# A change to a kernel

A Trainium2 kernel in raw Bass. Each change is traced through the code before it is run; then its result is given, and at the end why.

## The inputs

From the reference program:

~~~python
D_MODEL = 1024
BATCH = 1
SEQ = 256
DEPTH = 1
LRU_WIDTH = 1024
LRU_HEADS = 16
LRU_HEAD_DIM = LRU_WIDTH // LRU_HEADS
LRU_CONV = 4
LRU_C = 8.0
HYENA_WIDTH = 1024
HYENA_ORDER = 2
HYENA_CONV = 3
FILTER_EMB = 33
FILTER_BANDS = (FILTER_EMB - 1) // 2
FILTER_HIDDEN = 64
DECAY_FAST = 0.3
DECAY_SLOW = 1.5
DECAY_TARGET = 1e-2
N_BRANCHES = 2
IN_COLS = 2 * LRU_WIDTH + (HYENA_ORDER + 1) * HYENA_WIDTH + N_BRANCHES * D_MODEL
N_EXPERTS = 16
CAPACITY_FACTOR = 2
D_FF_EXPERT = 2 * D_MODEL
EPS = 1e-6
DEPTH_2 = 2
CHUNK = 64
N_MEM = 256
HEAD_DIM = 64
A_HEADS = 6
A_WIDTH = A_HEADS * HEAD_DIM
A_DECAY_LORA = 32
A_ICLR_LORA = 32
A_VRES_LORA = 32
A_GATE_LORA = 64
A_GN_EPS = 64e-5
A_PROJ = 3 * A_WIDTH + A_DECAY_LORA + A_ICLR_LORA + A_GATE_LORA
B_HEADS = 6
B_WIDTH = B_HEADS * HEAD_DIM
B_PREV_CHUNKS = 8
B_BAND = (B_PREV_CHUNKS + 1) * CHUNK
REL_MAX = 256
N_REL = CHUNK - 1 + REL_MAX + 1
C_GROUPS = 4
C_GROUP_DIM = 64
C_WIDTH = C_GROUPS * C_GROUP_DIM
X_HEADS = 4
def setup_inputs(seed=0):
    out = dict(first_inputs(seed))
    for name, value in second_inputs(seed + 1).items():
        if name != "x":
            out[name + "_2"] = value
    return out
def setup_inputs(seed=0):
    import zlib
    import numpy as np
    out = dict(_drawn_inputs(seed))
    spreads = {}
    factors = {'g_mix': 3.905,
     'lru_b_r': 8.0,
     'lru_b_i': 8.0,
     'conv_b_b': 8.0,
     'filt_b1': 5.806,
     'filt_b2': 2.816,
     'filt_freq': 8.0,
     'g_ffn': 3.399,
     'g_final': 4.459,
     'a_k_k_2': 8.0,
     'a_gn_b_2': 6.207,
     'b_q_gain_2': 5.756,
     'b_k_gain_2': 5.164,
     'norm_cross_2': 4.269,
     'norm_mem_2': 2.908,
     'x_q_gain_2': 4.378,
     'x_k_gain_2': 4.433}
    for name, (base, spread) in spreads.items():
        noise = np.random.default_rng([zlib.crc32(name.encode()), seed]).standard_normal(out[name].shape)
        drawn = base * np.exp(spread * noise) if base else spread * noise
        out[name] = __import__('jax').numpy.asarray(drawn.astype(out[name].dtype))
    for name, factor in factors.items():
        out[name] = (out[name] * factor).astype(out[name].dtype)
    return out
~~~

## The kernel

This version passes the check below. Parts that the changes do not touch are left out, as marked.

~~~python
import math
from contextlib import ExitStack
import numpy as np
import concourse.bass as bass
from concourse import mybir
F32 = mybir.dt.float32
F32R = mybir.dt.float32r
ALU = mybir.AluOpType
ACT = mybir.ActivationFunctionType
AXX = mybir.AxisListType.X
P = 128
T = 256
TT = T // P
D = 1024
KD = D // P
SLOT = 2048
RING = 4
ERING = 16
# ... lines 19 to 35 left out
    cols, at = {}, 0
# ... lines 37 to 51 left out
    cols, at = {}, 0
# ... lines 53 to 58 left out
def constants():
# ... lines 60 to 63 left out
    def put(name, a):
        c[:, cols[name]:cols[name] + a.shape[1]] = a
# ... lines 66 to 73 left out
    put("up32", ((i6 // CH == j6 // CH) & (j6 > i6)) * 1.0)
    put("ident64", (i6 == j6) * 1.0)
    put("iota", np.ones((P, 1)) * np.arange(1, CAP + 1)[None, :])
    put("chunk", (i // CH == np.arange(4)[None, :]) * 1.0)
    t = np.arange(T)[None, :]
    put("reset", np.ones((P, 1)) * (t % CH != 0))
    wins = np.array([[2, 8], [4, 16]])
    inv = np.zeros((P, 2, T))
    for half in range(2):
        for tile in range(2):
            inv[64 * half:64 * half + 64, tile] = 1.0 / np.minimum(t + 1, wins[half, tile])
# ... lines 85 to 98 stand in the diff
    f = np.linspace(1e-4, 15, 16, dtype=f4)[None, :]
    z = np.concatenate([tt, np.cos(w * f), -np.sin(w * f)], axis=-1)
    lo, hi = math.log(1e-2) / 1.5, math.log(1e-2) / 0.3
    deltas = np.abs(np.linspace(lo, hi, D, dtype=f4))[None, :]
    return {"consts": c, "dft": dft.astype(f4), "zT": np.ascontiguousarray(z.T.astype(f4)), "deltas": deltas.astype(f4)}
def stream_plan():
# ... lines 105 to 108 left out
    for part in ("w_a_out", "w_b_out", "w_o"):
        plan += [(part, i, part, i) for i in range(4)]
    moe = len(plan)
    after = []
# ... lines 113 to 127 left out
class Banks:
    def __init__(self, plan, banks, sems):
        self.banks, self.sems, self.reader, self.count, self.at = banks, sems, [], [], {}
# ... lines 131 to 139 left out
    def was_read(self, eng, key):
        g = self.at[key]
        eng.wait_ge(self.sems[self.reader[g]], self.count[g])
# ... lines 143 to 182 left out
        for half in range(2):
# ... lines 184 to 186 left out
        for half in range(2):
            for m in range(4):
                add("act", "spec_k", n, half, m)
        for half in range(2):
# ... lines 191 to 198 left out
    for tt in range(TT):
# ... lines 200 to 234 left out
        for tt in range(TT):
# ... lines 236 to 264 left out
def program(nc, A, out):
    ctx = ExitStack()
    with ctx:
# ... lines 268 to 274 left out
        def S(name):
            if name not in sems:
                sems[name] = ctx.enter_context(nc.semaphore(name))
            return sems[name]
# ... lines 279 to 284 left out
        sq = sb("sq", [P, KD, T])
# ... lines 286 to 291 left out
        hx, h_hi, h_lo = shared("hx", 2 * KD * T, [("h_hi", [P, KD, T]), ("h_lo", [P, KD, T])])
        h = sq
        SCR = 96 * 256
        scr, halves = shared("scr", SCR, [("halves", [P, 2 * KD * T])])
        ctx.enter_context(nc.sbuf_tensor("scr_rest", [P, SCR - 2 * KD * T], F32))
        psd = [ctx.enter_context(nc.psum_tensor(f"psd{i}", [P, 512], F32)) for i in range(4)]
        psx = [ctx.enter_context(nc.psum_tensor(f"psx{i}", [P, 512], F32)) for i in range(4)]
        def at(kib, *shape, parts=P):
            n = math.prod(shape)
            v = scr[0:parts, int(kib * 256):int(kib * 256) + n]
            assert kib * 256 + n <= SCR
            names = " ".join("abcd"[:len(shape)])
            return v if len(shape) == 1 else v.rearrange(
                f"p ({names}) -> p {names}", **{k: s for k, s in zip("abcd", shape)})
        def pc(name, i=0, lo=0, hi=P):
            return par[lo:hi, PCOL[name] + i:PCOL[name] + i + 1]
        def cst(name, n):
            return con[:, CCOL[name]:CCOL[name] + n]
        ident, ones, bones = cst("ident", P), cst("ones", P), cst("bones", P)
        eps_col = con[:, CCOL["eps"]:CCOL["eps"] + 1]
        gneps_col = con[:, CCOL["gneps"]:CCOL["gneps"] + 1]
        plan, MOE, after = stream_plan()
# ... lines 314 to 331 left out
        XB = Banks(small_plan(), psx, x_read)
# ... lines 333 to 337 left out
        def x_ready(eng, *key):
            eng.wait_ge(x_done, XB.at[key] + 1)
            return XB.bank(key)
# ... lines 341 to 359 left out
        def m2(bank):
            return bank[:, :].rearrange("p (m t) -> p m t", m=2)
# ... lines 362 to 367 left out
        def x_made(eng, part, l, i):
            if part == "g_final":
                eng.wait_ge(h_ready, 4 * NORMS.index(part) + i + 1)
            elif part in ("moe_acc", "ffn1", "ffn2"):
                XB.was_read(eng, (part, i) if l is None else (part, l, i))
            else:
                DB.was_read(eng, (part if l is None else (part, l), i))
        def hx_at(kib, *shape):
            n = math.prod(shape)
            names = " ".join("abcd"[:len(shape)])
            return hx[:, int(kib * 256):int(kib * 256) + n].rearrange(
                f"p ({names}) -> p {names}", **{k: s for k, s in zip("abcd", shape)})
# ... lines 380 to 388 stand in the diff
        weighted, PT, xs = at(12, TT, 4, CAP), at(13, T), at(14, KD, CAP)
        aff, lg, slots = at(15, TT, 16), at(15.25, TT, 16), at(15.5, TT, 16)
        sg_e, act_e, actT, ye = at(16, 512), at(18, 512), at(20, 4, P), at(22, 2, 512)
        wk, msk, slotT, ones16 = (at(26 + i, T, parts=16) for i in range(4))
        top8 = at(30, 8, parts=16)
        wr = v_first[:, 0, 0:KD * EXPERTS].rearrange("p (k e) -> p k e", k=KD)
        mem, mem_sq, rmem = at(40, KD, T), at(22, 2, 2, T), at(31, T)
        mem_n, kv_w = (x, sq), at(32, SLOT)
# ... lines 397 to 405 left out
        MATS = {n: [at(63 + 1.5 * (2 * i + p), HP, P) for p in range(2)] for i, n in enumerate(
# ... lines 407 to 432 left out
        def _(pe):
            act_halves = (h_hi, h_lo)
            def done(ins):
                ins.then_inc(x_done, 1)
# ... lines 437 to 469 left out
            def dense(key, rhs=act_halves, g=None, ready=None):
                b = m2(DB.claim(pe, key))
                w = cut(slot_of(key), k=KD)
                by_piece = g is not None or ready is not None
                tiles = [(m, k) for k in range(KD) for m in range(2)] if by_piece else [
                    (m, k) for m in range(2) for k in range(KD)]
                for m, k in tiles:
                    if g is not None and m == 0 and k % 2 == 0:
                        pe.wait_ge(h_ready, 4 * NORMS.index(g) + k // 2 + 1)
                    if ready and m == 0 and k % 2 == 0:
                        pe.wait_ge(S(ready[0]), ready[1] + k // 2 + 1)
                    if m == 0 and k == KD // 2:
                        rest_cut(slot_of(key))
                    c = slice(m * P, (m + 1) * P)
                    first = (m, k) == (0, 0) if by_piece else k == 0
                    mm = three(b[:, m, :], [v[:, k, c] for v in w], [v[:, k, :] for v in rhs],
                               first, k == KD - 1, skip_group_check=by_piece)
                mm.then_inc(slots_done, 1)
            def ffn(which, l):
                for f in range(FSTEPS + 1):
# ... lines 490 to 495 left out
                    if f:
# ... lines 497 to 514 left out
                        else:
                            rest_cut(n)
                            for dt in range(KD):
                                for i in range(2):
                                    mm = down(i, dt)
                                if dt % 2:
                                    done(mm)
# ... lines 522 to 525 left out
            for i in range(4):
                dense(("a_x", i), g="g_mix" if i == 0 else None)
            def conv_turn(part, i):
                DB.was_read(pe, ("hy_" + part, i))
                b = XB.claim(pe, ("hy_tr", part, i))
# ... lines 531 to 537 stand in the diff
                dense(("hy_" + part, i))
                if n:
                    conv_turn(*turns[n - 1])
            dense(("hy_x2", 0))
            conv_turn(*turns[-1])
            for i in range(1, 4):
                dense(("hy_x2", i))
# ... lines 545 to 557 left out
            for i in range(2):
                dense(("gates", i))
            lru_gates(1)
            for i in range(2, 8):
                dense(("gates", i))
            dense(("w_a_out", 0), ready=("lru_out", 0))
            b = XB.claim(pe, ("filt", 0))
            pe.wait_ge(S("filt_in"), 64)
            done(pe.matmul(b[0:64, 0:T], filt_w[0:33, 0:64], zT, start=True, stop=True))
            dense(("w_a_out", 1))
# ... lines 568 to 574 stand in the diff
            for n in range(2):
                pe.wait_ge(S(f"w3_in{n}"), 16)
# ... lines 577 to 594 stand in the diff
                    for f in range(2):
                        for im in range(2):
                            b = XB.claim(pe, ("spec_u", n, half, f, im))
                            m = 2 * im + f
                            for tt in range(TT):
                                mm = pe.matmul(b[:, :], fwd[:, tt, m * P:(m + 1) * P],
                                               v_tok[:, tt, half * 512:(half + 1) * 512],
# ... lines 602 to 624 stand in the diff
            for i in range(2):
                mm = pe.matmul(b[:, 0:T], ones, mem_sq[:, 0, i, :], start=(i == 0), stop=(i == 1))
            done(mm)
# ... lines 628 to 658 left out
            turn = psd[0][:, :].rearrange("p (b n) -> p b n", b=4)
# ... lines 660 to 730 left out
            for l in range(LAYERS):
# ... lines 732 to 820 left out
                def turned(tt, names):
                    for x_ in names:
                        src = {"a": al, "b": be, "k": kt, "v": ts[:, 6:9, :]}[x_]
# ... lines 824 to 849 left out
                for tt in range(TT):
# ... lines 851 to 876 left out
                    mats("P2", "AT", mat("A"), wait=after("A", "AT"))
# ... lines 878 to 1022 left out
        def _(act):
            def read(ins):
                ins.then_inc(x_read["act"], 1)
            def copy(o, i):
                return act.activation(o, i, ACT.Copy)
# ... lines 1028 to 1035 left out
            def cut_act(src, hi, ready=None):
# ... lines 1037 to 1039 left out
                else:
                    act.wait_ge(S("act_made"), pieces[0] - ffn_pieces[0])
                copy(hi, src).then_inc(S("act_hi_cut"), 1)
            ffn_pieces = [0]
            def cut_acts(src, hi, pieces_=range(4), mid=None):
                for i in pieces_:
                    two = slice(2 * i, 2 * i + 2)
                    cut_act(src[:, two, :], hi[:, two, :])
                if mid:
                    mid()
            def norm(g, part=None, l=None, src=None, hi=h_hi, each=None, between=None, before_cut=None, mid=None):
                q = NORMS.index(g)
                src = x if src is None else src
# ... lines 1053 to 1069 left out
            def scaled_hi(g, i, hi):
                pieces[0] += 1
                ffn_pieces[0] += 1
                for k in (2 * i, 2 * i + 1):
                    ins = act.activation(hi[:, k, :], x[:, k, :], ACT.Copy, scale=pc(g, k))
                ins.then_inc(S("act_hi_cut"), 1)
# ... lines 1076 to 1111 left out
            def lru(d, first, second):
                if d:
                    act.wait_ge(S("lru_scan"), 1)
                for kind, (dst, bias) in enumerate(((lr, "lru_b_r"), (li, "lru_b_i"))):
                    for i in range(4):
                        b = m2(x_ready(act, "lru", d, kind, i))
                        for m in range(2):
                            c = 2 * i + m
                            ins = act.activation(dst[:, c, :], b[:, m, :], ACT.Sigmoid, bias=pc(bias, 8 * d + c))
# ... lines 1121 to 1146 left out
                gates(i)
            cut_acts(le, h_hi)
            cut_ahead(cutter, ("gates", 7))
# ... lines 1150 to 1156 stand in the diff
                               scale=con[:, CCOL["negt"] + tt:CCOL["negt"] + tt + 1])
                act.drain()
# ... lines 1159 to 1167 stand in the diff
                cut_acts(gated, mn_hi, (i,))
            norm("g_ffn", "w_o", hi=None, each=lambda i: cut_ahead(cutter, ("w_o", i)))
            b = x_ready(act, "norm_mem")
            read(act.activation(rmem, b[:, 0:T], ACT.Sqrt, bias=eps_col, scale=1.0 / D))
# ... lines 1172 to 1180 left out
            def expert(pair, e, keys):
# ... lines 1182 to 1185 left out
                    copy(actT[:, :, :], psd[0][:, :].rearrange("p (b n) -> p b n", b=4)).then_inc(S("actT"), 1)
# ... lines 1187 to 1190 left out
                    copy(kv_st, psd[0][:, :]).then_inc(S("kv_read"), 1)
                    act.wait_ge(slots_done, PAIR * pair + first + ESLOTS)
                    copy(ye[:, 0, :], psd[2][:, :]).then_inc(S("ye_ready"), 1)
# ... lines 1194 to 1207 left out
            for l in range(LAYERS):
# ... lines 1209 to 1247 left out
                for m in range(2):
                    ins = act.activation(ycat[:, 6 + m, :], b[:, m, :], ACT.Copy, scale=pc(f"c_pool_scale{l}", m))
                read(ins)
                act.wait_ge(S("kk_raw"), l + 1)
                act.activation(sq[:, 0:3, :], kk, ACT.Square).then_inc(S("kk_sq"), 1)
# ... lines 1253 to 1257 left out
                for kind, (dst, bias) in enumerate(((rt, "a_w0"), (aa, "a_a0"), (gg, None))):
                    for i in range(2):
                        b = m2(x_ready(act, "lora", l, kind, i))
                        for m in range(2 if i == 0 else 1):
                            j = 2 * i + m
                            ins = copy(dst[:, j, :], b[:, m, :]) if bias is None else act.activation(
                                dst[:, j, :], b[:, m, :], ACT.Sigmoid, bias=pc(f"{bias}{l}", j))
                        read(ins)
                if l:
                    b = x_ready(act, "vdown", l)
                    read(copy(vtmp, b[0:32, 0:T]))
                    for i in range(2):
                        b = m2(x_ready(act, "vup", l, i))
                        for m in range(2 if i == 0 else 1):
                            j = 2 * i + m
                            ins = act.activation(yy[:, j, :], b[:, m, :], ACT.Sigmoid, bias=pc("a_v0", j))
# ... lines 1274 to 1307 left out
                act.activation(sq[:, 0:3, :], yy, ACT.Square).then_inc(S("yc_sq"), 1)
# ... lines 1309 to 1339 left out
        def _(dve):
            def read(ins):
                ins.then_inc(x_read["dve"], 1)
            def dread(ins):
                ins.then_inc(d_read["dve"], 1)
            def tt_(o, a, b, op):
                return dve.tensor_tensor(o, a, b, op)
            def cut_weights(j, n):
                words = KD * P if n in half_slot else SLOT
                for half in range(2):
                    dve.wait_ge(hi_cut, 2 * j + half + 1)
                    c = slice(half * words // 2, (half + 1) * words // 2)
                    tt_(w_lo[j % 2][:, c], ring[n % RING][:, c], w_hi[j % 2][:, c].bitcast(F32),
                        ALU.subtract).then_inc(lo_cut, 1)
# ... lines 1354 to 1359 left out
            def low(src, hi, lo, i, flag):
                two = slice(2 * i, 2 * i + 2)
                cut_act(src[:, two, :], hi[:, two, :], lo[:, two, :]).then_inc(S(flag), 1)
            def cut_acts(src, flag=None, pieces_=range(4)):
                dve.drain().then_inc(S("act_made"), len(pieces_))
                for i in pieces_:
                    two = slice(2 * i, 2 * i + 2)
                    cut_act(src[:, two, :], h_hi[:, two, :], h_lo[:, two, :])
                if flag:
                    dve.drain().then_inc(S(flag), 1)
            def norm(g, dst=None, src=None, halves_=(h_hi, h_lo), before_cut=None, mid=None):
                src = x if src is None else src
# ... lines 1372 to 1374 left out
                dst = h if dst is None else dst
                if before_cut:
                    before_cut()
                for i in range(5):
                    if i < 4:
                        for k in (2 * i, 2 * i + 1):
                            ins = dve.scalar_tensor_tensor(out=dst[:, k, :], in0=src[:, k, :], scalar=pc(g, k),
                                                           in1=rstd[:, :], op0=ALU.mult, op1=ALU.mult)
                        ins.then_inc(S("act_made") if halves_ else h_ready, 1)
                    if i and halves_:
                        two = slice(2 * i - 2, 2 * i)
                        cut_act(dst[:, two, :], *(v[:, two, :] for v in halves_)).then_inc(h_ready, 1)
                if mid:
                    mid()
            def scaled_low(g, i, hi, lo):
                pieces[0] += 1
                dve.wait_ge(S("act_hi_cut"), pieces[0])
                for k in (2 * i, 2 * i + 1):
                    ins = dve.scalar_tensor_tensor(out=lo[:, k, :], in0=x[:, k, :], scalar=pc(g, k),
                                                   in1=hi[:, k, :].bitcast(F32), op0=ALU.mult, op1=ALU.subtract)
                ins.then_inc(h_ready, 1)
# ... lines 1396 to 1463 left out
            def conv(b, dst, taps, centre, w, bias):
                b = m2(b)
                order = [centre] + [j for j in range(taps) if j != centre]
                for j in order:
                    o = j - centre
                    for m in range(2):
                        if o == 0:
                            ins = dve.tensor_scalar(dst[m], b[:, m, :], w(j, m), bias(m), ALU.mult, ALU.add)
                        else:
                            a0, a1 = max(0, -o), T - max(0, o)
                            ins = dve.scalar_tensor_tensor(out=dst[m][:, a0:a1], in0=b[:, m, a0 + o:a1 + o],
# ... lines 1475 to 1484 left out
            for part, base in (("v", 0), ("x1", 8), ("x2", 16)):
                for i in range(4):
                    cut_ahead(cutter, ("hy_" + part, i))
                    b = d_ready(dve, ("hy_" + part, i))
                    if part == "x2":
                        dst = [x2[:, 2 * i + m, :] for m in range(2)]
                    else:
                        dst = [sq[:, 2 * (i % 2) + m, :] for m in range(2)]
# ... lines 1493 to 1526 left out
            for i in range(4):
                two = slice(2 * i, 2 * i + 2)
                tt_(le[:, two, :], le[:, two, :], ga[:, two, :], ALU.mult).then_inc(S("act_made"), 1)
            cut_ahead(cutter, ("gates", 6))
            for i in range(4):
                low(le, h_hi, h_lo, i, "lru_out")
            cut_ahead(cutter, ("gates", 7))
            def gate_a(i):
                cut_ahead(cutter, ("w_a_out", i))
                b = m2(d_ready(dve, ("w_a_out", i)))
                dread(tt_(gated[:, 2 * i:2 * i + 2, :], b, gs[:, 2 * i:2 * i + 2, :], ALU.mult))
# ... lines 1538 to 1546 stand in the diff
                dve.drain()
                dve.tensor_scalar(k, k, L2, None, ALU.subtract)
                dve.drain()
                for part in (TWO_PI_HI, TWO_PI_LO):
                    dve.scalar_tensor_tensor(out=v, in0=k, scalar=-part, in1=v, op0=ALU.mult, op1=ALU.add)
                    dve.drain()
                dve.tensor_scalar(v, v, 3.1415925, -3.1415925, ALU.min, ALU.max)
# ... lines 1554 to 1584 stand in the diff
                        ui = x_ready(dve, "spec_u", n, half, f, 1)
                        tt_(f0, ui[:, :], ki, ALU.mult)
                        read(tt_(f1, ui[:, :], kr, ALU.mult))
# ... lines 1588 to 1604 stand in the diff
                two = slice(2 * i, 2 * i + 2)
                dread(tt_(sq[:, two, :], b, gs[:, KD + 2 * i:KD + 2 * i + 2, :], ALU.mult))
                dve.drain()
                tt_(gated[:, two, :], gated[:, two, :], sq[:, two, :], ALU.add).then_inc(S("act_made"), 1)
                low(gated, mn_hi, mn_lo, i, "merged")
            for i in range(4):
                cut_ahead(cutter, ("w_o", i))
                b = m2(d_ready(dve, ("w_o", i)))
                two = slice(2 * i, 2 * i + 2)
# ... lines 1614 to 1686 left out
            for l in range(LAYERS):
# ... lines 1688 to 1776 left out
                for dst, a_, b_ in ((be, aa, e2), (kt, k_, e2), (rt, r_, e1)):
                    tt_(dst[:, :, :], a_, b_, ALU.mult).then_inc(S("rw_scaled"), 1)
# ... lines 1779 to 1781 left out
                def masked(tt, name, n=64):
                    for p in range(2):
                        b = tri(x_ready(dve, name, l, tt, p), n)
                        for dst, mk in {"A": (("Aoff", "off32"), ("A", "low16")), "AT": (("AT", "up16"),),
                                        "BT": (("BT", "up32"),), "CT": (("CT", "upi32"),),
                                        "DT": (("DT", "upi32"),)}[name]:
                            ins = tt_(MATS[dst][p], b, mask(mk, n), ALU.mult)
# ... lines 1789 to 1884 left out
                for hd in range(4):
                    b = x_ready(dve, "xatt", l, hd)
                    read(dve.tensor_copy(xo[:, 2 * hd:2 * hd + 2, :], m2(b)))
                    dve.drain().then_inc(S("act_made"), 1)
# ... lines 1889 to 1897 left out
        def _(pool):
            def load(dst, src, flag):
                pool.dma_start(dst, src).then_inc(S(flag), 16)
            def sum_squares(g):
                s, q = squares_of.get(g, sq), 4 * NORMS.index(g)
# ... lines 1903 to 1908 left out
                pool.drain().then_inc(squares_summed, 1)
            d_ready(pool, ("a_x", 0))
            load(bd[:, :, :, :], A["lru_bd"].rearrange("p (s c n) -> p s c n", s=4, c=KD), "bd_in")
# ... lines 1912 to 1928 stand in the diff
            for i in range(4):
                two = mem[:, 2 * i:2 * i + 2, :]
# ... lines 1931 to 1944 left out
            for l in range(LAYERS):
# ... lines 1946 to 1958 left out
                src, start = up, 0
                for step, dst in ((1, wa), (2, wb), (4, wa), (8, wb)):
# ... lines 1961 to 1968 left out
                    src = dst
# ... lines 1970 to 1994 left out
        def _(sp):
            def slot(n, src, words=SLOT):
                if n >= RING:
                    sp.wait_ge(lo_cut, 2 * (n - RING + 1))
                sp.dma_start(ring[n % RING][:, 0:words], src).then_inc(land[n % RING], 16)
            sp.dma_start(x[:, :, :], A["xT"].rearrange("(k p) t -> p k t", p=P)).then_inc(S("x_in"), 16)
            sp.dma_start(con[:, :], A["consts"]).then_inc(S("con_in"), 16)
            sp.dma_start(par[:, :], A["params"]).then_inc(S("par_in"), 16)
            for n, (_, _, name, i) in enumerate(plan):
                slot(n, A[name][i])
            def expert_slot(s, pair):
                e8, t = 16 * pair + 8 * (s // ESLOTS), s % ESLOTS
                dst = e_ring[s % ERING]
                if t < 16:
                    src = A["w_gate" if t < 8 else "w_up"][bass.ds(e8 + t % 8, 1), :, :]
                    src = src.rearrange("a p c -> (a p) c")
                else:
                    src = A["w_down"][bass.ds(e8 + t - 16, 1), :, :, :].rearrange("a i p c -> p (a i) c")
                    dst = dst.rearrange("p (i c) -> p i c", i=2)
# ... lines 2014 to 2020 stand in the diff
                    sp.wait_ge(lo_cut, 2 * (MOE - RING + s - ERING_RING + 1))
                elif s == ERING_CUT:
                    sp.wait_ge(slots_done, MOE - 1)
                elif s == ERING_CUT + 2:
                    sp.wait_ge(slots_done, MOE)
                expert_slot(s, 0)
            def kv_slot(l, j):
                sp.dma_start(kv_w, A["x_wkv"][l, bass.ds(j, 1), :, :].rearrange("a p c -> (a p) c")).then_inc(
                    S("kv_w_landed"), 16)
            kv_slot(0, 0)
            with sp.Fori(0, EXPERTS // 2 - 1) as pair:
                for s in range(ERING, PAIR + ERING):
                    sp.wait_ge(slots_done, PAIR * pair + (MOE + s - ERING + 1))
                    expert_slot(s, pair)
                    if s == 16 + ERING - 1:
                        sp.wait_ge(S("kv_made"), 2 * pair + 1)
                        kv_slot(1, pair)
                    if s == ESLOTS + 16 + ERING - 1:
                        sp.wait_ge(S("kv_made"), 2 * pair + 2)
                        kv_slot(0, pair + 1)
            for s in range(ERING, PAIR):
                sp.wait_ge(slots_done, PAIR * (EXPERTS // 2 - 1) + MOE + s - ERING + 1)
                expert_slot(s, EXPERTS // 2 - 1)
                if s == 16 + ERING - 1:
                    sp.wait_ge(S("kv_made"), EXPERTS - 1)
                    kv_slot(1, EXPERTS // 2 - 1)
            for m, (_, _, name, (l, i)) in enumerate(after):
                n = AFTER + m
                if m < RING:
                    sp.wait_ge(slots_done, FREE + ERING_RING + m + 1)
                else:
                    sp.wait_ge(lo_cut, 2 * (dense_at[n - RING] + 1))
                src, words = A[name][l, i], SLOT
                dst = ring[n % RING][:, :]
                if name.endswith("_wo") and name.startswith("ffn"):
                    src = src.rearrange("i p c -> p i c")
                    dst = dst.rearrange("p (i c) -> p i c", i=2)
                elif name == "mix_in" and i == 10:
                    src, dst = src[:, 0:KD * P], dst[:, 0:KD * P]
                sp.dma_start(dst, src).then_inc(land[n % RING], 16)
            x_made(sp, "ffn2", LAYERS - 1, 3)
            sp.dma_start(out.rearrange("(k p) t -> p k t", p=P), x[:, :, :]).then_inc(S("out_stored"), 16)
            sp.wait_ge(S("out_stored"), 16)
def kernel(**inputs):
# ... lines 2065 to 2088 left out
    bd = np.zeros((2, 64, 2, 2, KD, 2, 64), np.float32)
    pw = np.zeros((LAYERS, 2, 64, 2, 2, 64), np.float32)
    for half in range(2):
        for kind, name in enumerate(("lru_w_r", "lru_w_i")):
            w = a[name][0].reshape(2, KD, 2, 64, 64)[:, :, half]
            bd[half, :, :, kind, :, half, :] = w.transpose(2, 0, 1, 3)
        pw[:, half, :, :, half, :] = a["c_pool_w_2"].reshape(LAYERS, 2, 2, 64, 64)[:, :, half].transpose(0, 2, 1, 3)
    i, j = np.arange(T)[:, None], np.arange(T)[None, :]
    rel = a["b_rel_bias_2"][:, :, np.clip(i - j, -63, 256) + 63]
    rel = np.where((i // 64 >= j // 64)[None, None], rel, np.float32(-1e30))
    rel = np.concatenate([rel[:, :, 0:P, 0:P], rel[:, :, P:T, :]], axis=3).transpose(0, 2, 1, 3)
    feed = {
# ... lines 2101 to 2108 stand in the diff
        "mix_in": np.stack([np.concatenate(
            [tiles(w[:, 0:2560]), np.pad(w[:, 2560:].reshape(KD, P, P).transpose(1, 0, 2).reshape(1, P, KD * P),
                                         ((0, 0), (0, 0), (0, SLOT - KD * P)))]) for w in a["w_in_2"]]),
        "mix_out": np.stack([tiles(w) for w in a["w_out_2"]]),
        "x_wkv": np.stack([tiles(w) for w in a["x_wkv_2"]]),
        "x_wq": np.stack([tiles(w) for w in a["x_wq_2"]]),
        "x_wo": np.stack([tiles(w) for w in a["x_wo_2"]]),
        "rel_bias": rel.reshape(LAYERS, P, 6 * 384), "pool_w": pw.reshape(LAYERS, P, 2 * P),
        "lora_up": np.concatenate([a["a_w_up_2"], a["a_a_up_2"], a["a_g_up_2"]], axis=1),
# ... lines 2118 to 2124 left out
    A, arrays = {}, {}
    for name, v in feed.items():
        arrays[f"in_{name}"] = np.ascontiguousarray(v)
        A[name] = nc.dram_tensor(f"in_{name}", v.shape, F32, kind="ExternalInput").ap()
# ... lines 2129 to 2132 left out
~~~

## The check

Each version is built for the chip and then run in the instruction-level simulator with its race detector on. The run must end, and the outputs must be finite and agree with the reference within bounds. A version can fail by a data race, a semaphore race, a deadlock, NaN or inf, wrong values, a read of memory that it has not written, or a refusal by the build. The simulator fills memory that was never written with NaN and refuses most reads of bytes that still belong to an earlier tile. The race detector takes semaphore waits and drains, with what follows from them, as order. Queue order serves between TensorE's matmuls and transposes, except in the row-tile case below; on another engine it does not order a compute instruction's write after an earlier compute instruction's read, whatever the distance. It also counts as data races, when nothing orders them, two engines on one PSUM bank and 32-partition quadrant, reads included; two matmuls from different row tiles of one tiling mode into one bank and quadrant; and two Pool instructions in which different Q7 cores both read or both write the same 16 partitions, the cores being counted from each operand's start partition. A wait on an engine's compute instruction covers its earlier compute instructions. Most reads of SBUF or PSUM bytes last written under another tensor's name are refused, padding included.

## Change 1, to the kernel above

~~~diff
--- before.py
+++ after.py
@@ -85,14 +85,14 @@
     put("invcnt", inv.reshape(P, 512))
     put("eps", np.full((P, 1), EPS))
     put("gneps", np.full((P, 1), GN_EPS))
-    put("negt", -(i + P * np.arange(2)[None, :]) / (T - 1.0))
-    m = np.arange(T, dtype=np.float64)
-    th = np.pi * (2 * m + 1) / (2 * T)
-    ang = np.arange(T)[:, None] * th[None, :]
-    fwd = np.concatenate([np.cos(ang), -np.sin(ang)], axis=1)
-    inv = np.concatenate([np.cos(ang).T, -np.sin(ang).T], axis=0) / T
-    dft = np.concatenate([fwd.reshape(2, P, 2 * T).transpose(1, 0, 2).reshape(P, 4 * T),
-                          inv.reshape(4, P, T).transpose(1, 0, 2).reshape(P, 4 * T)], axis=1)
+    put("negt", -(2 * i + np.arange(2)[None, :]) / (T - 1.0))
+    th = np.pi * (2 * np.arange(P, dtype=np.float64) + 1) / (2 * T)
+    t = 2 * np.arange(P)[:, None] + np.arange(2)[None, :]
+    cos, sin = np.cos(t[:, :, None] * th), np.sin(t[:, :, None] * th)
+    sign = np.array([1.0, -1.0])[None, :, None]
+    fwd = np.stack([cos, sign * cos, -sin, -sign * sin], axis=2)
+    inv = np.stack([cos, -sin], axis=2).transpose(3, 1, 2, 0) / T
+    dft = np.concatenate([fwd.reshape(P, 4 * T), inv.reshape(P, 2 * T)], axis=1)
     f4 = np.float32
     tt = np.linspace(0.0, 1.0, T, dtype=f4)[:, None]
     w = f4(2.0 * math.pi / T) * np.arange(T, dtype=f4)[:, None]
@@ -380,9 +380,12 @@
         xa, ga, gs = at(0, 8, T), at(8, 8, T), at(16, 16, T)
         v_tok, x1_tok, x2 = at(32, TT, D), at(40, TT, D), at(48, 8, T)
         bd, lr, li, le, lh = at(56, 4, 8, P), at(72, 8, T), at(80, 8, T), at(88, 8, T), sq
-        w3h, decay, taps_s, taps_d = at(56, 2, 2, 512, parts=64), at(64, TT, D), hx_at(0, TT, D), hx_at(8, TT, D)
-        spec_k, spec_y = at(72, 4, D), hx_at(0, 4, D)
-        fwd, inv = at(0, TT, 2 * T), at(4, 4, T)
+        w3h, bias_row, decay = at(56, 2, 512), at(60, D, parts=1), at(64, TT, D)
+        taps_of = [hx_at(8 * half, 2, TT, 512) for half in range(2)]
+        folds = [[hx_at(8 * half, TT, 2, 512) for half in range(2)], [at(64, TT, 2, 512), at(40, TT, 2, 512)]]
+        spec_k, k_parts, spec_y = at(72, 4, D), at(8, 4, 512), at(16, 4, 512)
+        taps_f = [sq[:, 4:8, :].rearrange("p (d a) t -> p d (a t)", d=2), at(20, 2, 512)]
+        fwd, inv = at(0, TT, 2 * T), at(4, TT, 2, P)
         filt_w, zT = rstd, at(72, T, parts=33)
         gated = at(88, 8, T)
         h_tok, onehot = at(0, TT, D), at(8, TT, EXPERTS, CAP)
@@ -531,7 +534,7 @@
                 for tt in range(TT):
                     for m in range(2):
                         mm = pe.transpose(b[:, (2 * tt + m) * P:(2 * tt + m + 1) * P],
-                                          sq[:, 2 * (i % 2) + m, tt * P:(tt + 1) * P], ident)
+                                          sq[:, 2 * (i % 2) + m, tt::TT], ident)
                 done(mm)
             turns = [(part, i) for part in ("v", "x1") for i in range(4)]
             for n, (part, i) in enumerate(turns):
@@ -568,7 +571,7 @@
             dense(("w_a_out", 2))
             pe.wait_ge(S("filt_sin"), 1)
             b = XB.claim(pe, ("filt", 1))
-            done(pe.matmul(b[0:64, 0:T], filt_w[0:64, 64:128], sq[0:64, 1, :], start=True, stop=True))
+            done(pe.matmul(b[:, 0:T], filt_w[0:64, 64:192], sq[0:64, 1, :], start=True, stop=True))
             dense(("w_a_out", 3))
             pe.wait_ge(S("filt_sin"), 2)
             pe.wait_ge(S("dft_in"), 16)
@@ -577,18 +580,17 @@
                 for half in range(2):
                     for tt in range(TT):
                         for d in range(2):
+                            r = slice(64 * d, 64 * d + 64)
                             b = XB.claim(pe, ("taps", n, half, tt, d))
-                            done(pe.matmul(b[:, :], sq[0:64, 2, tt * P:(tt + 1) * P], w3h[:, d, half, :],
-                                           start=True, stop=True))
+                            done(pe.matmul(b[:, :], sq[r, 2, tt::TT], w3h[r, half, :], start=True, stop=True))
                 for half in range(2):
-                    pe.wait_ge(S("taps_ready"), 2 * n + half + 1)
+                    pe.wait_ge(S("taps_s"), 4 * n + 2 * half + 2)
+                    pe.wait_ge(S("taps_d"), 4 * n + 2 * half + 2)
                     for m in range(4):
-                        src = taps_s if m < 2 else taps_d
+                        im, tt = divmod(m, 2)
                         b = XB.claim(pe, ("spec_k", n, half, m))
-                        for tt in range(TT):
-                            mm = pe.matmul(b[:, :], fwd[:, tt, m * P:(m + 1) * P],
-                                           src[:, tt, half * 512:(half + 1) * 512], start=(tt == 0), stop=(tt == 1))
-                        done(mm)
+                        done(pe.matmul(b[:, :], fwd[:, tt, 2 * im * P:(2 * im + 1) * P], taps_of[half][:, im, tt, :],
+                                       start=True, stop=True))
                 for half in range(2):
                     if n:
                         pe.wait_ge(S("z_tok"), 2 * half + 2)
@@ -602,23 +604,24 @@
                                                start=(tt == 0), stop=(tt == 1))
                             done(mm)
                 for i in range(4):
-                    if i % 2 == 0:
-                        pe.wait_ge(S("spec_y"), 4 * n + i + 2)
+                    half, j = divmod(i, 2)
+                    if j == 0:
+                        pe.wait_ge(S("spec_y"), 2 * n + half + 1)
+                    y = folds[n][half]
                     b = XB.claim(pe, ("inv", n, i))
                     if n == 0:
-                        tt, half = i % 2, i // 2
-                        for m in range(4):
-                            mm = pe.matmul(b[:, :], inv[:, m, tt * P:(tt + 1) * P],
-                                           spec_y[:, m, half * 512:(half + 1) * 512], start=(m == 0), stop=(m == 3))
+                        for c in range(2):
+                            mm = pe.matmul(b[:, :], inv[:, j, c, :], y[:, j, c, :], start=(c == 0), stop=(c == 1))
                     else:
-                        for c in range(2):
-                            for m in range(4):
-                                mm = pe.matmul(m2(b)[:, c, :], spec_y[:, m, (2 * i + c) * P:(2 * i + c + 1) * P],
-                                               inv[:, m, :], start=(m == 0), stop=(m == 3))
+                        for ch in range(2):
+                            col = (2 * j + ch) * P
+                            for tt in range(TT):
+                                for c in range(2):
+                                    mm = pe.matmul(m2(b)[:, ch, tt * P:(tt + 1) * P], y[:, tt, c, col:col + P],
+                                                   inv[:, tt, c, :], start=(c == 0), stop=(c == 1))
                     done(mm)
-            pe.wait_ge(S("z_cut"), 1)
             for i in range(4):
-                dense(("w_b_out", i))
+                dense(("w_b_out", i), ready=None if i else ("z_cut", 0))
             then_norm("w_o", "g_ffn", ("merged", 0), (mn_hi, mn_lo))
             b = XB.claim(pe, ("norm_mem",))
             pe.wait_ge(S("mem_squared"), 1)
@@ -1150,7 +1153,8 @@
             for i in range(2):
                 cut_ahead(cutter, ("w_a_out", 2 * i))
                 act.wait_ge(S("filt_red"), i + 1)
-                act.activation(sq[0:64, 1 + i, :], sq[0:64, 1 + i, :], ACT.Sin).then_inc(S("filt_sin"), 1)
+                v = sq[0:64 * (i + 1), 1 + i, :]
+                act.activation(v, v, ACT.Sin).then_inc(S("filt_sin"), 1)
             cut_ahead(cutter, ("w_a_out", 3))
             for tt in (0, 1):
                 act.activation(decay[:, tt, :], decay[:, 1, :], ACT.Exp,
@@ -1159,9 +1163,13 @@
             act.drain().then_inc(S("decay"), 1)
             for n in range(2):
                 for half in range(2):
+                    if n or half:
+                        act.wait_ge(S("spec_k"), 2 * n + half)
                     for m in range(4):
                         b = x_ready(act, "spec_k", n, half, m)
-                        read(copy(spec_k[:, m, half * 512:(half + 1) * 512], b[:, :]))
+                        ins = copy(k_parts[:, m, :], b[:, :])
+                        read(ins)
+                    act.drain().then_inc(S("k_parts"), 1)
             cut_acts(x2, h_hi)
             for i in range(4):
                 cut_ahead(cutter, ("w_b_out", i))
@@ -1538,9 +1546,10 @@
             DB.was_read(dve, ("gates", 7))
             for i in range(2):
                 gate_a(2 * i)
-                b = x_ready(dve, "filt", i)[0:64, 0:T]
-                v, k = sq[0:64, 1 + i, :], sq[0:64, 3, :]
-                read(dve.tensor_scalar(v, b, pc(f"filt_b{i + 1}", 0, 0, 64), pc("filt_freq", i, 0, 64),
+                r = 64 * (i + 1)
+                b = x_ready(dve, "filt", i)[0:r, 0:T]
+                v, k = sq[0:r, 1 + i, :], sq[0:r, 3, :]
+                read(dve.tensor_scalar(v, b, pc(f"filt_b{i + 1}", 0, 0, r), pc("filt_freq", i, 0, r),
                                        ALU.add, ALU.mult))
                 dve.drain()
                 dve.tensor_scalar(k, v, 1 / (2 * math.pi), L2, ALU.mult, ALU.add)
@@ -1554,31 +1563,33 @@
                 dve.drain().then_inc(S("filt_red"), 1)
                 gate_a(2 * i + 1)
             dve.wait_ge(S("decay"), 1)
-            bias_row = at(8, 2, D, parts=1)
-            f0, f1 = (sq[:, i:i + 2, :].rearrange("p a t -> p (a t)") for i in (4, 6))
-            dve.wait_ge(S("bias_in"), 16)
+            f0, f1 = taps_f[0][:, 0, :], taps_f[0][:, 1, :]
             for n in range(2):
+                dve.wait_ge(S(f"bias_in{n}"), 16)
                 for half in range(2):
                     cs = slice(half * 512, (half + 1) * 512)
                     for tt in range(TT):
-                        for d, dst in ((0, f0), (1, f1)):
+                        turn = 4 * n + 2 * half + tt
+                        f = taps_f[tt]
+                        if turn > 1:
+                            dve.wait_ge(S("taps_d"), turn - 1)
+                        for d in range(2):
                             b = x_ready(dve, "taps", n, half, tt, d)
-                            read(tt_(dst, b[:, :], decay[:, tt, cs], ALU.mult))
+                            read(tt_(f[:, d, :], b[:, :], decay[:, tt, cs], ALU.mult))
                         dve.drain()
                         if tt == 0:
-                            dve.memset(f1[0:1, :], 0.0)
-                            tt_(f0[0:1, :], f0[0:1, :], bias_row[:, n, cs], ALU.add)
+                            dve.memset(f[0:1, 1, :], 0.0)
+                            tt_(f[0:1, 0, :], f[0:1, 0, :], bias_row[:, cs], ALU.add)
                             dve.drain()
-                        tt_(taps_s[:, tt, cs], f0, f1, ALU.add)
-                        tt_(taps_d[:, tt, cs], f0, f1, ALU.subtract)
-                        dve.drain()
-                    dve.drain().then_inc(S("taps_ready"), 1)
+                        dve.drain().then_inc(S("taps_f"), 1)
+                        tt_(taps_of[half][:, 0, tt, :], f[:, 0, :], f[:, 1, :], ALU.add).then_inc(S("taps_s"), 1)
+                dve.wait_ge(S("taps_d"), 4 * n + 4)
                 for half in range(2):
-                    XB.was_read(dve, ("spec_k", n, half, 3))
                     cs = slice(half * 512, (half + 1) * 512)
+                    dve.wait_ge(S("spec_k"), 2 * n + half + 1)
                     for f in range(2):
                         kr, ki = spec_k[:, f, cs], spec_k[:, 2 + f, cs]
-                        yr, yi = spec_y[:, f, cs], spec_y[:, 2 + f, cs]
+                        yr, yi = spec_y[:, f, :], spec_y[:, 2 + f, :]
                         ur = x_ready(dve, "spec_u", n, half, f, 0)
                         tt_(yr, ur[:, :], kr, ALU.mult)
                         read(tt_(yi, ur[:, :], ki, ALU.mult))
@@ -1588,17 +1599,24 @@
                         dve.drain()
                         tt_(yr, yr, f0, ALU.subtract)
                         tt_(yi, yi, f1, ALU.add)
-                        dve.drain().then_inc(S("spec_y"), 1)
+                        dve.drain()
+                    for tt, op in enumerate((ALU.add, ALU.subtract)):
+                        ins = tt_(folds[n][half][:, tt, :, :], spec_y[:, 0:3:2, :], spec_y[:, 1:4:2, :], op)
+                    dve.drain().then_inc(S("spec_y"), 1)
                 for i in range(4):
                     b = x_ready(dve, "inv", n, i)
                     if n == 0:
                         tt, cs = i % 2, slice((i // 2) * 512, (i // 2 + 1) * 512)
                         read(tt_(v_tok[:, tt, cs], b[:, :], x1_tok[:, tt, cs], ALU.mult))
+                        if i % 2:
+                            dve.drain().then_inc(S("z_tok"), 2)
                     else:
-                        read(tt_(x2[:, 2 * i:2 * i + 2, :], m2(b), x2[:, 2 * i:2 * i + 2, :], ALU.mult))
-                    if n == 0 and i % 2:
-                        dve.drain().then_inc(S("z_tok"), 2)
-            cut_acts(x2, "z_cut")
+                        z = x2[:, 2 * i:2 * i + 2, :].rearrange("p c (n t) -> p c t n", t=TT)
+                        read(tt_(z, m2(b).rearrange("p c (t n) -> p c t n", t=TT), z, ALU.mult))
+                        dve.drain().then_inc(S("act_made"), 1)
+                        if i:
+                            low(x2, h_hi, h_lo, i - 1, "z_cut")
+            low(x2, h_hi, h_lo, 3, "z_cut")
             for i in range(4):
                 cut_ahead(cutter, ("w_b_out", i))
                 b = m2(d_ready(dve, ("w_b_out", i)))
@@ -1912,17 +1930,40 @@
             pool.wait_ge(S("lru_scan"), 2)
             load(zT, A["zT"], "filt_in")
             load(filt_w[0:33, 0:64], A["filt_w1"], "filt_in")
-            load(filt_w[0:64, 64:128], A["filt_w2"], "filt_in")
+            load(filt_w[0:64, 64:192], A["filt_w2"], "filt_in")
             load(decay[:, 1, :], A["deltas"].broadcast_to([P, D]), "filt_in")
-            load(at(0, 8 * T), A["dft"], "dft_in")
+            load(at(0, 6 * T), A["dft"], "dft_in")
             pool.wait_ge(S("lru_out"), 4)
-            load(at(8, 2 * D, parts=1), A["filt_bias"], "bias_in")
-            w3 = A["filt_w3"].rearrange("i (n d h c) -> n i d h c", n=2, d=2, h=2)
-            load(w3h[:, :, :, :], w3[0], "w3_in0")
-            x_ready(pool, "taps", 0, 1, 1, 1)
-            load(w3h[:, :, :, :], w3[1], "w3_in1")
+            def filter_of(n):
+                load(bias_row, A["filt_bias"][:, n * D:(n + 1) * D], f"bias_in{n}")
+                load(w3h[:, :, :], A["filt_w3"][n].rearrange("p (h c) -> p h c", h=2), f"w3_in{n}")
+            def differences(n):
+                for half in range(2):
+                    for tt in range(TT):
+                        pool.wait_ge(S("taps_f"), 4 * n + 2 * half + tt + 1)
+                        f = taps_f[tt]
+                        pool.tensor_tensor(taps_of[half][:, 1, tt, :], f[:, 0, :], f[:, 1, :], ALU.subtract).then_inc(
+                            S("taps_d"), 1)
+            def k_folds(n):
+                for half in range(2):
+                    pool.wait_ge(S("k_parts"), 2 * n + half + 1)
+                    if n:
+                        pool.wait_ge(S("spec_y"), half + 1)
+                    cs = slice(half * 512, (half + 1) * 512)
+                    for f, op in enumerate((ALU.add, ALU.subtract)):
+                        pool.tensor_tensor(spec_k[:, f:3 + f:2, cs], k_parts[:, 0:3:2, :], k_parts[:, 1:4:2, :], op)
+                    pool.drain().then_inc(S("spec_k"), 1)
+            filter_of(0)
+            differences(0)
+            XB.was_read(pool, ("taps", 0, 1, 1, 1))
+            pool.wait_ge(S("taps_s"), 4)
+            filter_of(1)
+            k_folds(0)
+            differences(1)
+            k_folds(1)
             pool.wait_ge(S("z_tok"), 4)
             load(wr, A["w_router"].rearrange("(k p) e -> p k e", p=P), "wr_in")
+            pool.wait_ge(S("z_cut"), 4)
             load(mem[:, :, :], A["memT"].rearrange("(k p) t -> p k t", p=P), "mem_in")
             DB.was_read(pool, ("w_b_out", 3))
             pool.wait_ge(S("mem_in"), 16)
@@ -2014,7 +2055,7 @@
                 sp.dma_start(dst, src).then_inc(e_land[s % ERING], 16)
             for s in range(ERING):
                 if s == ERING_SCR:
-                    sp.wait_ge(S("z_cut"), 1)
+                    sp.wait_ge(S("z_cut"), 4)
                 elif s == ERING_SCR + 5:
                     sp.wait_ge(S("merged"), 4)
                 elif ERING_RING <= s < ERING_RING + RING:
@@ -2101,8 +2142,9 @@
         "xT": a["x"][0].T, "memT": a["mem_2"][0].T, "params": params,
         "w_in": tiles(a["w_in"][0]), "w_a_out": tiles(a["w_a_out"][0]), "w_b_out": tiles(a["w_b_out"][0]),
         "w_o": tiles(a["w_o"][0]),
-        "lru_bd": bd.reshape(P, -1), "filt_w1": a["filt_w1"][0], "filt_w2": a["filt_w2"][0],
-        "filt_w3": a["filt_w3"][0], "filt_bias": a["filt_bias"].reshape(1, 2 * D),
+        "lru_bd": bd.reshape(P, -1), "filt_w1": a["filt_w1"][0],
+        "filt_w2": np.concatenate([a["filt_w2"][0]] * 2, axis=1),
+        "filt_w3": a["filt_w3"][0].reshape(64, 2, 2, D).transpose(1, 2, 0, 3).reshape(2, P, D), "filt_bias": a["filt_bias"].reshape(1, 2 * D),
         "w_router": a["w_router"][0],
         "w_gate": a["w_gate"].reshape(EXPERTS * KD, P, FE), "w_up": a["w_up"].reshape(EXPERTS * KD, P, FE),
         "w_down": a["w_down"].reshape(EXPERTS * 8, 2, P, D),
~~~

### Trace

1. Hunks in order.
   - constants: `negt` becomes 2i+tt; `dft` shrinks to 6T columns (folded frequencies).
   - Views: `w3h` 56–60 KiB, `bias_row` 60–64, `k_parts` 8–16, `spec_y` 16–24, `taps_f[1]` 20–24, `taps_f[0]` in `sq[:, 4:8]`, `taps_of` and `folds[0]` in `hx`, `folds[1]` at 64–72 and 40–48.
   - PE: stride-2 transposes, a 128-row second filter layer, taps from two 64-row tiles, single-matmul `spec_k`, new `inv`, and a piecewise `w_b_out` start.
   - ACT: `Sin` on 128 rows; copies into `k_parts`; semaphore `k_parts`.
   - DVE: alternating taps buffers, `taps_f`, `taps_s`, spectrum folds, `z_cut` counted to 4.
   - Pool: `filter_of`, `differences`, `k_folds`, a `z_cut` wait before `mem`.
   - SP waits for `z_cut` 4. Host: `filt_w2` doubled, `filt_w3` restacked.

2. Is the folded transform right? `fwd` blocks are cos, sign·cos, −sin, −sign·sin: angles θ and θ+π. For m in 0..127 the second set is conjugate to old indices 255..128, so all 256 real-signal frequencies are present. The inverse for even t adds low and high, and for odd t subtracts. `folds` does add for tt=0 and subtract for tt=1 on rows 0,2 and 1,3. Sizes: `fwd` is 128×1024 and `inv` 128×512, together 6T=1536, landing at 0–4 and 4–6 KiB. The math holds.

3. Do the kernel halves agree? PE m=2·im+tt puts the even and odd partials into `k_parts[:, m]`. Pool reads rows 0,2 and 1,3, and writes `spec_k[:, f:3+f:2, cs]`: rows 0,2 by add, rows 1,3 by subtract. DVE reads `kr = spec_k[:, f]` and `ki = spec_k[:, 2 + f]`, which matches low and high for f=0 and 1.

4. Is token order consistent? `tt::TT` in the transposes and in the taps gives token 2n+tt; `negt` matches, and t=0 is still partition 0 of tt=0. In the last `inv`, i=3 gives half 1, j=1, so channels 6 and 7; `"p c (n t) -> p c t n"` puts the result back in natural order in `x2`. Consistent.

5. Second filter layer. `filt_w[0:64, 64:192]` yields 128 outputs, and host `filt_w3` after `transpose(1, 2, 0, 3)` puts direction d at partitions 64d. But `pc("filt_b2", 0, 0, r)` and `pc("filt_freq", 1, 0, r)` now read partitions 64–127 of `par`. The packing of `params` stands in left-out lines, which the diff does not alter. If those rows were zero, the second direction would be wrong; nothing printed says so. This stays open.

6. Row tiles: taps d=0 and d=1 use rows 0–63 and 64–127. Each has its own `XB.claim` over four `psx` banks, so adjacent ones are in different banks. A bank returning to use has been read by DVE, which already waited on the earlier matmul.

7. Taps buffers, by turn. Turns 0 and 1 fill both buffers without a wait; turn 2 waits `taps_d` ≥1, turn 3 ≥2, turn 7 ≥6: the Pool read two turns earlier. DVE's own earlier read is separated by the intervening turn's `dve.drain()`. The bias row and the memset sit between drains. Pool waits `taps_f` per turn, after the drain.

8. Does `spec_y` (rows 2 and 3 are 20–24 KiB) overwrite `taps_f[1]` while it is being read? Pool's reads close with `dve.wait_ge(S("taps_d"), 4 * n + 4)`. DVE's own last `taps_s` add has no drain after it. For n=0, `spec_k` ≥1 follows Pool's `taps_s` ≥4. For n=1, `spec_k` ≥3 only implies `taps_s` ≥7. However, `ur = x_ready(...)` comes before the first `spec_y` write, and PE reaches `spec_u` only after its half-1 waits for `taps_s` and `taps_d` ≥8. The add is covered.

9. `hx` reuse. `folds[0][half]` overwrites `taps_of[half]` after `spec_k` ≥half+1, which follows ACT's wait on that half's four PE matmuls. The n=1 taps begin after all `inv` 0 banks are ready, so PE has finished with `folds[0]`. In n=1 the folds leave `hx`, so ACT and DVE may cut `x2` into `h_hi` and `h_lo` during `inv` 1: PE's last `hx` reads were `spec_k`, earlier in its queue. PE then reads bytes written under those names.

10. `folds[1]`: 64–72 was `decay`, last read in turn 7 before later drains (half 0's spectrum steps drain before folding). 40–48 was `x1_tok`, last read in `inv` 0, followed by the `z_tok` drain. Pool's `mem` load into 40–48 waits `z_cut` ≥4, which follows DVE's reading of the last `inv` bank, so PE has read `folds[1]`.

11. `k_parts` and `spec_k` handshakes. ACT waits `spec_k` 1, 2, 3 before overwriting `k_parts`. Pool waits `k_parts` 1..4, and for n=1 `spec_y` 1, 2, so DVE has finished with the old half. Both drain before incrementing. `bias_row` and `w3h` are reloaded after `taps_s` ≥4 and `XB.was_read` of the last taps. The old `spec_y` counts were per f; now one per half, and PE waits 1, 2, 3, 4.

12. Deadlock? n=0: Pool finishes four differences, then loads, then `k_folds(0)`; ACT's half-1 copies need only the first fold. PE's `spec_k` claims wait on DVE in half 0 and on ACT in half 1, and DVE waits on Pool: no cycle. n=1: taps wait `w3_in1`, loaded before `k_folds(0)`; `differences(1)` all precede `k_folds(1)`, and PE needs them first too. DVE's turn 4 needs `taps_d` ≥3, already met.

13. The `x2` cut: each `inv` step drains and adds 1 to `act_made`, ACT's four `cut_act` calls take them in turn, and `low` follows one piece behind. The total is four, as the former drain gave. PE's first `w_b_out` waits `z_cut` 1..4 at k=0, 2, 4, 6. `low` follows the high cut through left-out lines; its use for `lru_out` has the same form.

14. Operands: Pool touches only SBUF, every new Pool tensor op starts at partition 0, matmul outputs are at most 512 fp32, and one bank. As the Trainium skill's PSUM page has it, a later first matmul clears accumulate bits but keeps data, so the four sequential groups of `inv` 1 in one bank keep finished results.

15. Weighing: no printed line gives a fault. The riskiest new access is `spec_y` over `taps_f[1]` in n=1, closed by `ur = x_ready(dve, "spec_u", n, half, f, 0)` behind PE's `taps_s` wait. The unresolved point is the upper 64 rows of the filter parameters, which could only give wrong values. The forecast is a pass.

Verdict before the run: it passes the check (chance of passing: 77 in 100).

### Result

The version passed the check.

## Why change 1 passed

A near version failed with a data race:

~~~text
RaceCondition: Single-core race (core 0)
WRITE(scr) without proper synchronization with prior op WRITE(scr) that updates mem_in to 16, but this WRITE only waited on mem_in >= 0. The prior op is SDMA packets on SWDGE queue 0 (qPoolDynamic) engines 0,1,2,3,4,5,6,7,8,9,10,11,12,13,14,15 (#11 on engine 0).
Prior Instruction I-20326 :  PL DMACopy out=[dt.float32@scr_set+10240:[[24576, 128], [256, 8], [1, 256]]] in=[dt.float32@in_memT_set:[[256, 128], [32768, 8], [1, 256]]] queue=qPoolDynamic mode=Copy oob_is_err=True cce_op=AluOpType.bypass single_packet=False ant_dge_precooked=False  update:S[mem_in]+=16
[cut]
~~~

From that version to this one:

~~~diff
--- before.py
+++ after.py
@@ -1964,4 +1964,5 @@
             pool.wait_ge(S("z_tok"), 4)
             load(wr, A["w_router"].rearrange("(k p) e -> p k e", p=P), "wr_in")
+            pool.wait_ge(S("z_cut"), 4)
             load(mem[:, :, :], A["memT"].rearrange("(k p) t -> p k t", p=P), "mem_in")
             DB.was_read(pool, ("w_b_out", 3))
~~~

The tightest spot is 40–48 KiB of `scr`. Change 1 adds a late tenant there: `folds[1]` has `at(40, TT, 2, 512)` as its second half, over the old `x1_tok`, and `mem` is `at(40, KD, T)`. DVE writes that half in n=1, half 1, and PE reads it in the `inv` matmuls of i=2 and 3.

Before the change, Pool's `pool.wait_ge(S("z_tok"), 4)` was enough for the `mem` load, since `x1_tok` is last read in n=0. With the new tenant it is not, because n=1 starts after it.

The near version lacks only `pool.wait_ge(S("z_cut"), 4)`. Its message names I-20326, the `memT` DMA, at `scr_set+10240`, which is 40 × 256 words. A later WRITE(scr) waited only on `mem_in >= 0`. That writer is not named; likely it is DVE's fold into `folds[1][1]`.

With the line, the load starts after the fourth `low` increment. That follows DVE's read of the last `inv` bank, hence PE's last read of the fold. The rule that unordered accesses to the same bytes, at least one of them a write, are a race comes from the check and its message.

On a chip. No chip run of this version is shown, and a pass in the simulator leaves that open.

The trace in hindsight. Step 10 decided it: it saw that `folds[1]` covers 40–48 KiB and that `mem` lands there, and closed the overlap with `z_cut` ≥4. The near run fails without that line. Step 15 ranked `spec_y` over `taps_f[1]` as the riskiest access instead; its ordering holds as argued in step 8.



The pass settles step 5's doubt for these inputs: the filter parameters in partitions 64–127 are good enough to meet the bounds. Steps 5, 6 and 13 lean on left-out lines: the packing of `params`, `Banks.claim`, and the body of `cut_act`.

To carry over. When a change gives a scratch range a later tenant, find the next load into that range and check that its wait follows the new tenant's last reader, not only the old tenant's.
